# A change to a kernel

A Trainium2 kernel in raw Bass. Each change is traced through the code before it is run; then its result is given, and at the end why.

## The inputs

From the reference program:

~~~python
D_MODEL = 1024
BATCH = 1
SEQ = 256
DEPTH = 1
D_RNN = 1024
RNN_BLOCKS = 16
RNN_BLOCK = D_RNN // RNN_BLOCKS
CONV_W = 4
RGLRU_C = 8.0
N_HEADS = 8
HEAD_DIM = 64
V_DIM = 2 * HEAD_DIM
ATT_QK = N_HEADS * 2 * HEAD_DIM
ATT_V = N_HEADS * V_DIM
Q_BLOCK = 128
N_BRANCH = 2
D_IN = 2 * D_RNN + 2 * ATT_QK + ATT_V + N_BRANCH * D_MODEL
NUM_BUCKETS = 32
MAX_EXACT = NUM_BUCKETS // 2
MAX_DISTANCE = 128
N_EXPERTS = 32
TOP_K = 4
D_FF = D_MODEL
SWIGLU_LIMIT = 7.0
SWIGLU_ALPHA = 1.702
MOE_BLOCK = 128
EPS = 1e-6
NEG_INF = -1e30
kernel_name = 'hybrid_rglru_diffattn_moe_block'
_drawn_inputs = setup_inputs
def setup_inputs(seed: int = 0) -> dict:
    key = jax.random.key(seed)
    ks = jax.random.split(key, 32)
    L = DEPTH
    def nrm(k, shape, scale):
        return jax.random.normal(k, shape, jnp.float32) * scale
    a0 = jax.random.uniform(ks[9], (L, D_RNN), jnp.float32, 0.9, 0.999)
    return {
        'x': nrm(ks[0], (BATCH, SEQ, D_MODEL), 1.0),
        'norm_mix_g': 1.0 + nrm(ks[1], (L, D_MODEL), 0.05),
        'w_in': nrm(ks[2], (L, D_MODEL, D_IN), D_MODEL ** -0.5),
        'conv_w': nrm(ks[3], (L, CONV_W, D_RNN), CONV_W ** -0.5),
        'conv_b': nrm(ks[4], (L, D_RNN), 0.02),
        'w_rg_a': nrm(ks[5], (L, RNN_BLOCKS, RNN_BLOCK, RNN_BLOCK), RNN_BLOCK ** -0.5),
        'b_rg_a': nrm(ks[6], (L, RNN_BLOCKS, RNN_BLOCK), 0.02),
        'w_rg_x': nrm(ks[7], (L, RNN_BLOCKS, RNN_BLOCK, RNN_BLOCK), RNN_BLOCK ** -0.5),
        'b_rg_x': nrm(ks[8], (L, RNN_BLOCKS, RNN_BLOCK), 0.02),
        'lru_lambda': jnp.log(a0) - jnp.log1p(-a0),
        'diff_lambda_q1': nrm(ks[10], (L, HEAD_DIM), 0.1),
        'diff_lambda_k1': nrm(ks[11], (L, HEAD_DIM), 0.1),
        'diff_lambda_q2': nrm(ks[12], (L, HEAD_DIM), 0.1),
        'diff_lambda_k2': nrm(ks[13], (L, HEAD_DIM), 0.1),
        'subln_g': 1.0 + nrm(ks[14], (L, V_DIM), 0.05),
        'rel_bias_table': nrm(ks[15], (NUM_BUCKETS, N_HEADS), 0.3),
        'w_proj_rnn': nrm(ks[16], (L, D_RNN, D_MODEL), D_RNN ** -0.5),
        'w_proj_att': nrm(ks[17], (L, ATT_V, D_MODEL), ATT_V ** -0.5),
        'w_out': nrm(ks[18], (L, D_MODEL, D_MODEL), D_MODEL ** -0.5),
        'norm_ffn_g': 1.0 + nrm(ks[19], (L, D_MODEL), 0.05),
        'w_router': nrm(ks[20], (L, D_MODEL, N_EXPERTS), D_MODEL ** -0.5),
        'b_router': nrm(ks[21], (L, N_EXPERTS), 0.01),
        'w_gate_e': nrm(ks[22], (L, N_EXPERTS, D_MODEL, D_FF), D_MODEL ** -0.5),
        'b_gate_e': nrm(ks[23], (L, N_EXPERTS, D_FF), 0.02),
        'w_up_e': nrm(ks[24], (L, N_EXPERTS, D_MODEL, D_FF), D_MODEL ** -0.5),
        'b_up_e': nrm(ks[25], (L, N_EXPERTS, D_FF), 0.02),
        'w_down_e': nrm(ks[26], (L, N_EXPERTS, D_FF, D_MODEL), D_FF ** -0.5),
        'b_down_e': nrm(ks[27], (L, N_EXPERTS, D_MODEL), 0.02),
        'norm_final_g': 1.0 + nrm(ks[28], (D_MODEL,), 0.05),
    }
def setup_inputs(seed=0):
    import zlib
    import numpy as np
    out = dict(_drawn_inputs(seed))
    spreads = {}
    factors = {'b_rg_a': 20.541,
     'b_rg_x': 14.037,
     'diff_lambda_q1': 4.374,
     'b_gate_e': 6.717,
     'b_up_e': 8.0,
     'b_down_e': 6.354,
     'b_router': 2.73}
    for name, (base, spread) in spreads.items():
        noise = np.random.default_rng([zlib.crc32(name.encode()), seed]).standard_normal(out[name].shape)
        drawn = base * np.exp(spread * noise) if base else spread * noise
        out[name] = __import__('jax').numpy.asarray(drawn.astype(out[name].dtype))
    for name, factor in factors.items():
        out[name] = (out[name] * factor).astype(out[name].dtype)
    return out
~~~

## The kernel

This version passes the check below. Parts that the changes do not touch are left out, as marked.

~~~python
import math
from contextlib import ExitStack
import numpy as np
import concourse.bass as bass
from concourse import mybir
F32 = mybir.dt.float32
BF16 = mybir.dt.bfloat16
I32 = mybir.dt.int32
ALU = mybir.AluOpType
ACT = mybir.ActivationFunctionType
AX_X = mybir.AxisListType.X
P = 128
D = 1024
KC = D // P
T = 256
TT = T // P
H = 8
HD = 64
VD = 128
RB = 64
NBUCKET = 32
NE = 32
# ... lines 23 to 26 left out
AHEAD = 5
BODY = 2
# ... lines 29 to 31 left out
CH = 512
HALF = CH // 2
NQ = 2
HEAD_ROWS = 32
GATE_BANKS = [0, 2, 3, 4, 5, 6, 7, 1]
KQ = KC // NQ
# ... lines 38 to 46 left out
V_CONVW, V_CONVB, V_BA, V_BX, V_LAM, V_SUB, V_FFN = 0, 32, 40, 48, 56, 64, 65
NV = 73
COLUMN = {"xr": 0, "gr": D, "q": 2 * D, "k": 3 * D, "v": 4 * D, "g0": 5 * D, "g1": 6 * D}
# ... lines 50 to 64 stand in the diff
    return unit(BLOCKED[j], n) + 1
def block_out(j, n):
    return unit("k") + (2 * j + n if j < 4 else 4 + j + n)
# ... lines 68 to 74 stand in the diff
    for m in range(DIFFS):
        n = T - 1 - m
# ... lines 77 to 85 left out
gate_inputs_loaded conv_swapped_mid conv_swapped_high bias_tables_loaded
lambda_vectors_loaded bias_tile_loaded last_steps_loaded first_steps_loaded steps_ahead_loaded low_half_then_late_tables_loaded
# ... lines 88 to 100 stand in the diff
weight_ready table_turned table_out jobs_ready late_columns_done job_table_ready
low_scaled low_sums_ready result_squared result_std result_inverse fin_high fin_first_low fin_last_low""".split()
# ... lines 103 to 105 left out
def hybrid_block(nc, A, out):
    with ExitStack() as ctx:
# ... lines 108 to 112 left out
        WU = sb("w_up_sb", [P, KC, D])
        WD = sb("w_down_sb", [P, KC, D])
        wst = WD[:, :, :].rearrange("p a n -> p (a n)").rearrange("p (s k n) -> p s k n", s=2, k=KC)
        arena = sb("arena", [P, 12, 2048])
        def tile(n, a=KC, off=0, size=2048):
            return arena[:, n, off:off + size].rearrange("p (a b) -> p a b", a=a)
        hT = tile(0)
# ... lines 120 to 130 left out
        qT = tile(7)
# ... lines 132 to 201 left out
        last = [ctx.enter_context(nc.psum_tensor(f"bank{i}", [P, 512], F32)) for i in (6, 7)]
        bank = edge + [two[:, n, :] for two in both for n in range(2)] + last
        def halves(ps):
            return ps[:, :].rearrange("p (a b) -> p a b", a=2)
        def quarters(ps):
            return ps[:, :].rearrange("p (a b) -> p a b", a=4)
# ... lines 208 to 216 left out
        token_sums = [WU[:, 0:2, :].rearrange("p a n -> p (a n)")[:, n * CH:(n + 1) * CH].rearrange("p (k t) -> p k t", k=KQ)
# ... lines 218 to 223 left out
        DQ = [wst[:, n // 2, n % 2 * KQ:(n % 2 + 1) * KQ, :] for n in range(4)]
        UQ = WU[:, 2:4, :].rearrange("p a n -> p (a n)").rearrange("p (k n) -> p k n", k=KQ)
        EQ, OQ, VQ = tile(8, KQ), tile(0, KQ), tile(10, KQ)
        xr_blocks, xr_two = (DQ[0], DQ[2], DQ[1], DQ[3]), EQ
        blocks_at = [(WQ[0], WQ[1], WQ[2], DQ[0]), (WQ[0], WQ[3], DQ[3], DQ[2]),
                     (WQ[0], DQ[1], WQ[1], DQ[0]), (WQ[0], WQ[3], DQ[2], UQ),
                     (DQ[0], DQ[1], DQ[3], DQ[2]), (DQ[0], VQ, EQ, DQ[3])]
        sums_at = [(WQ[1], EQ, UQ, DQ[1]), (WQ[3], WQ[2], EQ, UQ), (DQ[1], DQ[3], WQ[2], EQ), (WQ[3], WQ[1], DQ[3], WQ[2]),
                   (DQ[1], EQ, UQ, OQ), (VQ, DQ[1], UQ, OQ)]
        block_tile = [kT, xrT, iT, rT, xcT, xcT]
# ... lines 234 to 244 stand in the diff
        s = {n: sem(n) for n in SIGNALS}
        job = {n: sem(f"job_{n}") for n in JOB_SIGNALS}
        chunk_loaded = [sem("chunk_loaded_0"), sem("chunk_loaded_1")]
        half_loaded = [[sem(f"ring_{n}_loaded_{q}") for q in range(NQ)] for n in range(RING)]
        quarter_loaded = [[sem(f"{name}_quarter_{q}_loaded") for q in range(NQ)] for name in ("first_down", "next_up")]
        last_down_loaded = [[sem(f"last_down_{b}_loaded_{q}") for q in range(NQ)] for b in range(2)]
# ... lines 251 to 256 stand in the diff
        def pair_slot(i, x):
            m = 6 * i + x
# ... lines 259 to 270 left out
        def _(eng):
            eng.dma_start(hn[:, 0, :], A["x"][0, 0:P, :]).then_inc(x_loaded[0], 16)
            eng.dma_start(gain[:, :], A["norm_mix_g"].rearrange("l (c p) -> (l c) p", p=P)).then_inc(s["gain_then_block_21_loaded"], 16)
            for b in (0, 2, 1, 3):
                rows, col = b // 2 * CH, COLUMN["xr"] + b % 2 * CH
                src = A["w_in"][0][rows:rows + CH, col:col + CH].rearrange("(k p) n -> p k n", p=P)
                if b == 0:
                    eng.dma_start(xr_blocks[0][:, 0:2], src[:, 0:2]).then_inc(xr_loaded[0], 16)
                    eng.dma_start(hn[:, 1, :], A["x"][0, P:T, :]).then_inc(x_loaded[1], 16)
# ... lines 280 to 282 left out
            def chunk(i):
                m, c = STREAM[i]
                w, col = A["w_in"][0], COLUMN[m] + c * CH
                src = w[:, col:col + CH].rearrange("(k p) n -> p k n", p=P)
                place = value_low if m == "v" else wst[:, c]
                eng.dma_start(place, src).then_inc(chunk_loaded[i % 2], 16)
# ... lines 289 to 308 left out
            for g, name in enumerate(["w_rg_a", "w_rg_x"]):
                for half in range(2):
                    src = A[name][0].rearrange("(n b) c d -> b c n d", b=2)[half]
                    rows = half ^ g
# ... lines 313 to 328 left out
            def expert_load(m, slot, q, expert):
                if m == "w_down_e":
                    rows = D // NQ
                    src = A[m][0][expert, q * rows:(q + 1) * rows, :].rearrange("a (p k) n -> p (a k) n", p=P)
                else:
                    src = A[m][0][expert, :, :].rearrange("a (p k) n -> p (a k) n", p=P)[:, q * KQ:(q + 1) * KQ, :]
                eng.dma_start(ring[slot][:, q * KQ:(q + 1) * KQ, :], src).then_inc(half_loaded[slot][q], 16)
            def quarter_load(m, slot, first, expert, done):
                if m == "w_down_e":
                    q = first // KQ
                    src = A[m][0][expert, q * CH:(q + 1) * CH, :].rearrange("a (p k) n -> p (a k) n", p=P)
                    src = src[:, first % KQ:first % KQ + 2, :]
                else:
                    src = A[m][0][expert, :, :].rearrange("a (p k) n -> p (a k) n", p=P)[:, first:first + 2, :]
# ... lines 343 to 349 stand in the diff
                                  xcT[half * RB:(half + 1) * RB, first:last, :]).then_inc(swapped, 16)
# ... lines 351 to 356 stand in the diff
                if m == "w_down_e":
                    q = first // KQ
                    src = A[m][0][expert, q * CH:(q + 1) * CH, :].rearrange("(p k) n -> p k n", p=P)
                    src = src[:, first % KQ:last - q * KQ, :]
                else:
                    src = A[m][0][expert, :, :].rearrange("(p k) n -> p k n", p=P)[:, first:last, :]
                eng.dma_start(ring[slot][:, first:last, :], src).then_inc(done, 16)
            def apart(x, m, expert, done):
                k, place = step_apart[x]
                src = A[m][0][expert, :, :].rearrange("(p k) n -> p k n", p=P)
                eng.dma_start(place, src[:, k, :]).then_inc(done, 16)
            def block_load(j, b):
                m = BLOCKED[j]
                w = A[{"prnn": "w_proj_rnn", "patt": "w_proj_att"}[m] if j >= 4 else "w_in"][0]
                rows, col = b // 2 * CH, (COLUMN[m] if j < 4 else 0) + b % 2 * CH
                eng.wait_ge(block_loaded[b], 16 * (j + 1))
                eng.dma_start(blocks_at[j][b], w[rows:rows + CH, col:col + CH].rearrange("(k p) n -> p k n", p=P)
# ... lines 374 to 377 left out
            swap_halves(2, 4, s["conv_swapped_high"])
# ... lines 379 to 395 stand in the diff
            eng.wait_ge(s["sums_ready"], block_sums(0, 3))
# ... lines 397 to 486 left out
            def load_quarters(i, x, expert, used, early):
                for q in range(NQ):
# ... lines 489 to 491 left out
                    first, last = q * KQ + 2, KC - 1 if q else KQ
# ... lines 493 to 517 left out
            first = expert_of(more * (2 * BODY) + 2 * AHEAD)
            second = expert_of(more * (2 * BODY) + (2 * AHEAD + 1))
# ... lines 520 to 523 left out
            for q in range(NQ):
                place_free(more, AHEAD, 4, q)
                rows = A["w_down_e"][0][first, q * CH:(q + 1) * CH, :].rearrange("a (p k) n -> p (a k) n", p=P)
# ... lines 527 to 530 left out
            for h in range(2):
                for q in range(NQ):
                    rows = A["w_down_e"][0][second, q * CH:(q + 1) * CH, h * CH:(h + 1) * CH].rearrange("a (p k) n -> p (a k) n", p=P)
# ... lines 534 to 548 left out
        def _(eng):
# ... lines 550 to 577 left out
            for m in range(3):
                done = 1 + 4 * m
# ... lines 580 to 600 left out
        def _(eng):
            eng.wait_ge(s["identity_ready"], 2)
            eng.activation(st[:, 0, 3:4], ident[:, 0:1], ACT.Sqrt)
            def norm_low(t):
                eng.wait_ge(s["norm_turned"], 2 * t + 1)
                for c in range(KC // 2):
                    eng.activation(hT[:, c, t * P:(t + 1) * P], bank[2 + 2 * t][:, c * P:(c + 1) * P],
                                   ACT.Copy, scale=gainT[:, c:c + 1]
                                   ).then_inc(s["norm_low_ready"], 1)
            for t in range(TT):
                eng.wait_ge(x_loaded[t], 16)
                eng.activation(tile(2 + t)[:, 0:4, :].rearrange("p a b -> p (a b)"), hn[:, t, :], ACT.Square,
                               scale=D ** -0.5, accum_out=small[:, t, 0:1]).then_inc(s["x_squared"], 1)
                eng.wait_ge(s["x_ms"], t + 1)
                eng.activation(small[:, t, 3:4], small[:, t, 2:3], ACT.Sqrt).then_inc(s["x_std"], 1)
                if t == 0:
                    eng.wait_ge(s["rows_ready"], 1)
                    norm_low(0)
# ... lines 619 to 631 stand in the diff
                if j == 4:
                    eng.wait_ge(s["rnn_ready"], 1)
                if j == 5:
                    eng.wait_ge(s["prnn_gated"], 4)
                eng.wait_ge(s["unit_done"], block_done(j, 0))
                eng.activation(block_quarters[j][2], quarters(block_bank(j, 0)), ACT.Copy
                               ).then_inc(s["unit_out"], 1)
            def block_first_quarter_out(j):
                eng.wait_ge(s["unit_done"], block_done(j, 2))
                ps = quarters(block_bank(j, 2))
# ... lines 642 to 645 left out
                ins.then_inc(s["unit_out"], 1)
            def block_tanh(j):
                g = block_tile[j]
                eng.wait_ge(s["parts_ready"], block_parts(j, 5))
                eng.activation(g[:, 0:KQ, P:T], g[:, 0:KQ, P:T], ACT.Tanh, scale=0.5)
                eng.activation(g[:, KQ:KC, :], g[:, KQ:KC, :], ACT.Tanh, scale=0.5).then_inc(s["tanh_ready"], 1)
            eng.wait_ge(s["unit_done"], xr_done(2))
            eng.activation(xr_quarters[0], quarters(xr_bank[2]), ACT.Copy).then_inc(s["unit_out"], 6)
            eng.wait_ge(s["softplus_in"], 1)
            eng.activation(sp[:, 1, :], sp[:, 0, :], ACT.Exp, scale=-1.0).then_inc(s["softplus_exp"], 1)
            eng.wait_ge(s["unit_done"], unit("v") + 1)
            eng.activation(part_one, bank[2][:, :], ACT.Copy).then_inc(s["unit_out"], 1)
            eng.wait_ge(s["unit_done"], unit("v", 3) + 1)
            eng.activation(part_five, bank[5][:, :], ACT.Copy).then_inc(s["unit_out"], 7)
            eng.activation(st[:, 0, 3:4], ident[:, 0:1], ACT.Sigmoid)
            eng.wait_ge(s["rows_ready"], 2)
            for n in range(KC):
                eng.wait_ge(s["gates_done"], n + 1)
                for b in range(2):
                    g, c = n % 2, 2 * CONV_ORDER[n // 2] + b
                    col = (V_BA, V_BX)[g] + c
# ... lines 667 to 672 stand in the diff
            for c in range(KC):
                eng.activation(xrT[:, c, :], rT[:, c, :], ACT.Exp, scale=sp[:, 4, c:c + 1]
# ... lines 675 to 690 stand in the diff
                b = h % 2
                eng.wait_ge(s["scores_ready"], h + 1)
# ... lines 693 to 695 left out
            def weights_out(h):
# ... lines 697 to 699 left out
                eng.activation(wT[:, :], bank[6][:, 0:384], ACT.Copy).then_inc(s["weights_out"], 1)
# ... lines 701 to 745 left out
            for n, (t, lo, wide) in enumerate(PIECES):
                part = x2[:, t, lo:lo + wide]
# ... lines 748 to 766 left out
            def one_pair(it, i, another=True):
# ... lines 768 to 775 left out
                def output_out(b):
                    ps = bank[1 if b else 3]
# ... lines 778 to 824 left out
        def _(eng):
# ... lines 826 to 831 left out
            def norm_high(t):
                eng.wait_ge(s["norm_turned"], 2 * t + 2)
                for c in range(KC // 2, KC):
                    eng.tensor_scalar(hT[:, c, t * P:(t + 1) * P], bank[3 + 2 * t][:, (c - 4) * P:(c - 3) * P],
                                      gainT[:, c:c + 1], None, ALU.mult
                                      ).then_inc(s["norm_high_ready"], 1)
            for t in range(TT):
                eng.wait_ge(s["x_squared"], t + 1)
                eng.tensor_scalar(small[:, t, 2:3], small[:, t, 0:1], EPS, None, ALU.add).then_inc(s["x_ms"], 1)
                eng.wait_ge(s["x_std"], t + 1)
                link(eng.reciprocal(small[:, t, 4:5], small[:, t, 3:4]))
                eng.tensor_scalar(hn[:, t, :], hn[:, t, :], small[:, t, 4:5], None, ALU.mult
                                  ).then_inc(s["x_normed"], 1)
# ... lines 845 to 849 left out
            first, second = hT[:, :, 0:P], hT[:, :, P:T]
            xr_11, xr_12, xr_21, xr_22 = xr_blocks
            norm_high(1)
            eng.wait_ge(xr_loaded[0], 16)
            eng.wait_ge(xr_loaded[1], 16)
# ... lines 855 to 875 stand in the diff
            def xr_part(n, out, part, done):
                eng.wait_ge(s["unit_done"], xr_done(n))
                if done:
                    eng.wait_ge(s["parts_ready"], done)
                eng.tensor_tensor(out, part, quarters(xr_bank[n]), ALU.add).then_inc(s["parts_ready"], 1)
            eng.wait_ge(s["unit_out"], 1)
# ... lines 882 to 895 left out
            eng.wait_ge(chunk_loaded[0], 32)
            eng.wait_ge(chunk_loaded[1], 32)
            eng.tensor_tensor(weight_sums[0], high[:, 0:KQ], low[:, 0:KQ], ALU.subtract).then_inc(s["sums_ready"], 1)
# ... lines 899 to 923 left out
            eng.tensor_tensor(weight_sums[2], high[:, KQ:KC], high[:, 0:KQ], ALU.subtract).then_inc(s["sums_ready"], 1)
            eng.wait_ge(s["conv_ready"], 4)
            eng.wait_ge(s["unit_out"], unit("v") + 1)
            eng.wait_ge(s["unit_done"], unit("v", 1) + 1)
            eng.tensor_tensor(vS[:, 0, 0:CH], part_one, bank[3][:, :], ALU.add).then_inc(s["parts_ready"], 1)
            eng.wait_ge(s["unit_done"], unit("v", 4) + 1)
            eng.tensor_tensor(part_two_sum, part_one, bank[6][:, :], ALU.add).then_inc(s["parts_ready"], 1)
            eng.wait_ge(s["unit_out"], unit("v", 1) + 1)
            eng.wait_ge(s["parts_ready"], PARTS_OF_XR + 2)
            eng.tensor_tensor(part_sum, part_two_sum, part_five, ALU.add).then_inc(s["parts_ready"], 1)
            eng.wait_ge(s["parts_ready"], PARTS_OF_XR + 3)
            eng.tensor_tensor(vS[:, 0, CH:D], part_sum, bank[4][:, :], ALU.add).then_inc(s["parts_ready"], 1)
            eng.wait_ge(s["parts_ready"], PARTS_OF_XR + 4)
            eng.wait_ge(s["unit_done"], unit("v", 7) + 1)
            eng.tensor_tensor(part_sum, part_two_sum, bank[1][:, :], ALU.add).then_inc(s["parts_ready"], 1)
# ... lines 939 to 944 stand in the diff
            link(eng.tensor_tensor(sp[:, 2, :], sp[:, 1, :], sp[:, 3, :], ALU.mult))
# ... lines 946 to 956 left out
            eng.wait_ge(s["lambda_vectors_loaded"], 64)
# ... lines 958 to 963 stand in the diff
            link(eng.tensor_scalar(lam[:, 6:7], pvT[:, V_SUB:V_SUB + 1], 1.0 - LAM_INIT, None, ALU.mult))
            def block_sum(j, n):
                b11, b12, b21, b22 = blocks_at[j]
                one, two, three, four = sums_at[j]
                if n == 0:
                    eng.wait_ge(block_loaded[0], 16 * (j + 2))
                    eng.wait_ge(block_loaded[1], 16 * (j + 2))
                    ins = eng.tensor_tensor(one, b12, b11, ALU.subtract)
                if n == 1:
# ... lines 973 to 978 stand in the diff
                    if j > 0:
                        eng.wait_ge(s["unit_done"], block_done(j - 1, (0, 1, 1, 1, 6, 3)[j]))
                    else:
                        eng.wait_ge(s["parts_ready"], PARTS_OF_VALUE)
                    eng.wait_ge(s["sums_ready"], block_sums(j, 2))
                    ins = eng.tensor_tensor(three, two, b11, ALU.subtract)
                if n == 3:
                    eng.wait_ge(block_loaded[2], 16 * (j + 2))
# ... lines 987 to 993 stand in the diff
                        eng.wait_ge(s["unit_done"], block_done(4, 5))
                    ins = eng.tensor_tensor(four, b21, two, ALU.subtract)
                ins.then_inc(s["sums_ready"], 1)
            def block_part(j, n):
                if n == 0 or n == 2 and j < 4:
                    return
                _, q12, q21, q22 = block_quarters[j]
                done = {1: 0, 2: 1, 3: 1, 4: 2, 5: 3, 6: 4}[n]
                eng.wait_ge(s["unit_done"], block_done(j, n))
                if n == 1:
                    eng.wait_ge(s["unit_out"], block_out(j, 1))
                    if j > 0:
                        eng.wait_ge(s["scan_ready"], 1)
                    if j == 5:
                        eng.wait_ge(s["prnn_gated"], 4)
                else:
                    eng.wait_ge(s["parts_ready"], block_parts(j, done))
                ps = quarters(block_bank(j, n))
                if n == 2:
                    gated(j, 0, ps)
                    return
                out, part = {1: (q12, q21), 3: (q22, q12), 4: (q22, q22), 5: (q21, q12), 6: (q12, q12)}[n]
                eng.tensor_tensor(out, part, ps, ALU.add).then_inc(s["parts_ready"], 1)
                if j >= 4 and n > 3:
                    eng.wait_ge(s["parts_ready"], block_parts(j, n - 1))
                    quarter = {4: 3, 5: 2, 6: 1}[n]
                    gated(j, quarter, block_quarters[j][quarter])
            def gated(j, quarter, part):
                g = block_quarters[j - 2][quarter]
                ins = eng.scalar_tensor_tensor(out=g, in0=g, scalar=1.0, in1=part, op0=ALU.add, op1=ALU.mult)
                if j == 4:
                    ins.then_inc(s["prnn_gated"], 1)
                    return
                link(ins)
                eng.wait_ge(s["prnn_gated"], 4)
                merged = block_quarters[2][quarter]
                eng.tensor_tensor(merged, merged, g, ALU.add).then_inc(s["merged"], 1)
            def token_sum(j, n):
                ready, base = (s["rnn_ready"], 1) if j == 4 else (s["att_ready"], 4)
                first, second = block_tokens[j][:, :, 0:P], block_tokens[j][:, :, P:T]
                sums = block_token_sums[j]
                eng.wait_ge(ready, base if n in (0, 2) else base + n // 2 + 1)
# ... lines 1036 to 1039 left out
                a, b, op = ((second[:, 0:KQ], second[:, KQ:KC], ALU.add), (sums[0], first[:, 0:KQ], ALU.subtract),
                            (first[:, 0:KQ], second[:, 0:KQ], ALU.subtract), (first[:, KQ:KC], sums[1], ALU.subtract))[n]
                eng.tensor_tensor(sums[n], a, b, op).then_inc(ready, 1)
            def scan(channels):
                for c in channels:
# ... lines 1045 to 1066 stand in the diff
            block_sum(1, 2)
            block_part(0, 4)
            block_sum(1, 3)
            block_part(0, 5)
            block_part(0, 6)
# ... lines 1072 to 1162 left out
            for copy in range(3):
                rows = slice(copy * NE, (copy + 1) * NE)
# ... lines 1165 to 1174 left out
            def mix(n):
                t, lo, wide = PIECES[n]
                eng.wait_ge(s["out_done"], n + 1)
                part = x2[:, t, lo:lo + wide]
# ... lines 1179 to 1222 left out
            def input_in(q, ps, done, first=0, count=KQ):
                scale = g2T[:, q * KQ + first:q * KQ + first + count].rearrange("p (c a) -> p c a", a=1).to_broadcast([P, count, P])
# ... lines 1225 to 1298 left out
            def one_pair(it, i, another=True):
# ... lines 1300 to 1320 left out
                first = iota_slot[:, :].rearrange("p (a b) -> p a b", a=2)
# ... lines 1322 to 1367 left out
        def _(eng):
# ... lines 1369 to 1377 left out
            def turn(src, t, ready, turned):
                for half in range(2):
                    eng.wait_ge(ready[half], t + 1)
# ... lines 1381 to 1385 left out
            def xr_product(n):
                ps = xr_bank[n]
                xr_11, xr_12, xr_21, xr_22 = xr_blocks
                if n in (0, 2, 6):
                    eng.wait_ge(xr_loaded[{0: 0, 2: 2, 6: 3}[n]], 16)
                if n == 2:
# ... lines 1392 to 1398 stand in the diff
                    eng.wait_ge(s["parts_ready"], 2)
                if n == 5:
                    eng.wait_ge(s["unit_out"], 7)
                tokens, w = ((hT[:, 0:KQ, 0:P], xr_11), (token_sums[1], xr_two), (hT[:, KQ:KC, 0:P], xr_21),
                             (token_sums[2], xr_11), (token_sums[0], xr_12), (hT[:, KQ:KC, P:T], xr_21),
                             (token_sums[3], xr_22))[n]
                for i in range(KQ * KQ):
# ... lines 1406 to 1410 left out
                    if n == 0 and f == 0:
                        eng.wait_ge(s["norm_low_ready"], k + 1)
                    ins = eng.matmul(ps[:, f * P:(f + 1) * P], w[:, k, f * P:(f + 1) * P], tokens[:, k, :],
                                     start=(n not in (2, 6) and i == 0), stop=(k == KQ - 1), skip_group_check=True)
                ins.then_inc(s["unit_done"], 1)
            turn(hn, 0, [s["x_normed"]] * 2, s["norm_turned"])
            xr_product(0)
# ... lines 1418 to 1443 stand in the diff
            eng.wait_ge(s["constants_ready"], 1)
# ... lines 1445 to 1449 left out
            def value_product(lhsT, w, ps, count=1):
# ... lines 1451 to 1453 left out
            first, second, low, high = hT[:, :, 0:P], hT[:, :, P:T], value_low, value_high
            eng.wait_ge(chunk_loaded[0], 32)
# ... lines 1456 to 1459 left out
            eng.wait_ge(chunk_loaded[1], 32)
            value_product(token_sums[3], high[:, KQ:KC], bank[4])
            eng.wait_ge(s["sums_ready"], SUMS_OF_XR + 1)
            eng.wait_ge(s["parts_ready"], 4)
# ... lines 1464 to 1469 left out
            eng.wait_ge(s["parts_ready"], 5)
            value_product(token_sums[2], weight_sums[2], bank[1], 2)
            eng.wait_ge(s["gate_inputs_loaded"], 96)
            eng.wait_ge(s["unit_out"], unit("v", 7) + 1)
            eng.wait_ge(s["parts_ready"], PARTS_OF_XR + 4)
            for n in range(KC // 2):
# ... lines 1476 to 1478 left out
                if n == 3:
                    eng.wait_ge(s["parts_ready"], PARTS_OF_XR + 6)
                for b in range(2):
                    c = 2 * CONV_ORDER[n] + b
                    for g, turned in enumerate((xcT, xcS)):
                        for half in range(2):
                            rows = slice((half ^ g) * RB, (half ^ g) * RB + RB)
                            ins = eng.matmul(bank[GATE_BANKS[2 * n + g]][half * RB:(half + 1) * RB, b * T:(b + 1) * T],
                                             gate_blocks[rows, g * KC + c, :], turned[rows, c, :],
# ... lines 1488 to 1497 stand in the diff
                b11, _, b21, b22 = blocks_at[j]
# ... lines 1499 to 1505 stand in the diff
                        eng.wait_ge(s["head_out" if n else "weights_out"], H)
                    else:
                        eng.wait_ge(s["parts_ready"], block_parts(3, 5))
                elif n == 2:
                    eng.wait_ge(s["unit_out"], block_out(j, 1))
                elif n == 4 and j == 4:
                    eng.wait_ge(s["prnn_gated"], 1)
                elif n == 4 and j < 4:
                    eng.wait_ge(s["unit_out"], block_out(j, 2))
                elif n == 5 or n == 6 or j < 5:
                    eng.wait_ge(s["parts_ready"], block_parts(j, {3: 1, 5: 2, 6: 3}[n]))
# ... lines 1517 to 1528 left out
                tokens, w = ((a[:, 0:KQ, 0:P], b11), (sums[1], two), (a[:, KQ:KC, 0:P], b21), (sums[2], three),
                             (sums[0], one), (a[:, KQ:KC, P:T], four), (sums[3], b22))[n]
                for f in range(KQ):
                    for k in range(KQ):
                        ins = eng.matmul(ps[:, f * P:(f + 1) * P], w[:, k, f * P:(f + 1) * P], tokens[:, k, :],
                                         start=(n in (0, 1, 3, 4) and f == 0 and k == 0), stop=(k == KQ - 1),
                                         skip_group_check=True)
# ... lines 1536 to 1589 left out
            for n in range(4):
                rows = slice(n * HEAD_ROWS, (n + 1) * HEAD_ROWS)
                eng.matmul(bank[2 + n][:, :], ones[rows, 0:P], orr[rows], start=True, stop=True
# ... lines 1593 to 1595 left out
            for n in range(7):
                block_product(5, n)
# ... lines 1598 to 1604 stand in the diff
                    eng.wait_ge(s["mask_ready"], 1)
                for k in range(KC):
# ... lines 1607 to 1610 left out
                    ins = eng.matmul(bank[n % 2][:, 0:wide], iT[:, k, t * P:(t + 1) * P],
                                     out_weights[c][:, k, lo - c * CH:lo - c * CH + wide], start=(k == 0), stop=(k == KC - 1))
                ins.then_inc(s["out_done"], 1)
# ... lines 1614 to 1749 left out
            for copy in range(3):
                rows = slice(copy * NE, (copy + 1) * NE)
# ... lines 1752 to 1916 left out
~~~

## The check

Each version is built for the chip and then run in the instruction-level simulator with its race detector on. The run must end, and the outputs must be finite and agree with the reference within bounds. A version can fail by a data race, a semaphore race, a deadlock, NaN or inf, wrong values, a read of memory that it has not written, or a refusal by the build. The simulator fills memory that was never written with NaN and refuses most reads of bytes that still belong to an earlier tile.

## Change 1, to the kernel above

~~~diff
--- before.py
+++ after.py
@@ -50,15 +50,20 @@
 BLOCKED = ["k", "gr", "g0", "g1", "prnn", "patt"]
 STREAM = [(m, c) for m in ["xr", "v", "q"] for c in range(D // CH)]
 XR_ORDER = (0, 2, 4, 1, 3, 6, 5)
+Q_ORDER = (0, 4, 2, 1, 3, 5, 6)
 CONV_ORDER = (2, 3, 0, 1)
 UNITS = [("xr", 0, n) for n in XR_ORDER]
-UNITS += [(m, c, b) for m, c in STREAM[2:] for b in range(4 if m == "v" else 2)]
+UNITS += [(m, c, b) for m, c in STREAM[2:4] for b in range(4)]
+UNITS += [("q", 0, n) for n in Q_ORDER]
 UNITS += [(m, 0, n) for m in BLOCKED for n in range(7)]
 SUMS_OF_XR, PARTS_OF_XR = 6, 6
 SUMS_OF_VALUE, PARTS_OF_VALUE = SUMS_OF_XR + 4, PARTS_OF_XR + 7
+PARTS_OF_QUERY = PARTS_OF_VALUE + 6
 PIECES = [(0, 0, CH), (0, CH, CH), (1, 0, CH), (1, CH, CH // 2), (1, CH + CH // 2, CH // 2)]
 def unit(name, n=0):
     return [i for i, (m, _, _) in enumerate(UNITS) if m == name][n]
+def q_done(n):
+    return unit("q") + Q_ORDER.index(n) + 1
 def xr_done(n):
     return XR_ORDER.index(n) + 1
 def block_done(j, n):
@@ -68,7 +73,7 @@
 def block_sums(j, n):
     return SUMS_OF_VALUE + 4 * j + n
 def block_parts(j, n):
-    return PARTS_OF_VALUE + 5 * j + n
+    return PARTS_OF_QUERY + 5 * j + n
 def bucket_onehot():
     out = np.zeros((NBUCKET + 1, DIFFS), np.float32)
     half = NBUCKET // 2
@@ -88,13 +93,13 @@
 final_norm_loaded
 fourth_then_early_quarter_loaded first_quarters_used  x_again_loaded residual_copied out_stored
 warm_tile_ready identity_ready constants_ready bias_rows_cleared bias_row_terms triangle_ready job_tiles_cleared
-token_sums_ready x_squared x_ms x_std x_normed norm_turned norm_low_ready norm_high_ready
+token_then_query_sums_ready x_squared x_ms x_std x_normed norm_turned norm_low_ready norm_high_ready
 sums_ready parts_ready bias_vector_done lambda_sums_ready lambda_exps_ready softplus_in
 softplus_exp softplus_ready conv_ready gates_done gates_out decay_ready multiplier_in
 multiplier_ready scan_ready gelu_square gelu_in tanh_ready rnn_ready
 scores_done scores_ready exps_done weights_ready weights_turned weights_out head_done head_out
 heads_squared heads_summed heads_scaled heads_std att_ready merged mixed
-unit_done unit_out prnn_gated out_loaded_0 out_loaded_1 out_done router_scaled
+unit_done unit_out prnn_gated query_b12_then_out_0_loaded query_b22_then_out_1_loaded out_done router_scaled
 mixed_squared mixed_ms mixed_std ffn_turned ffn_low_out ffn_high_out
 logits_done top_ready route_exps mask_ready slots_done slot_columns_ready early_selection counts_done overflow_ready ends_done
 first_gathered first_input
@@ -234,11 +239,15 @@
         block_tokens = [hT, hT, hT, hT, yrT, yaT]
         att_sums = [arena[:, 7, n * CH:(n + 1) * CH].rearrange("p (k t) -> p k t", k=KQ) for n in range(4)]
         block_token_sums = [token_sums] * 5 + [att_sums]
+        query_11, query_12, query_21, query_22 = DQ[0], EQ, DQ[1], tile(9, KQ)
+        query_one, query_two, query_three, query_four = EQ, DQ[2], DQ[3], DQ[1]
+        query_bank = [bank[n] for n in (0, 3, 0, 4, 2, 5, 2)]
+        query_quarters = [qT[:, n * KQ:(n + 1) * KQ, ::-1][:, :, t * P:(t + 1) * P] for t in range(TT) for n in range(2)]
         xr_bank = [bank[n] for n in (0, 4, 0, 5, 1, 0, 1)]
         xr_quarters = [xrT[:, n * KQ:(n + 1) * KQ, t * P:(t + 1) * P] for t in range(TT) for n in range(2)]
         def block_bank(j, n):
             if j < 4:
-                return bank[(unit(BLOCKED[j], n) - unit("q")) % 2]
+                return bank[(unit(BLOCKED[j], n) - unit("k")) % 2]
             return bank[6 + n % 2] if j == 4 else bank[(0, 1, 0, 2, 3, 2, 3)[n]]
         block_quarters = [[g[:, n * KQ:(n + 1) * KQ, t * P:(t + 1) * P] for t in range(TT) for n in range(2)] for g in block_tile]
         scratch = nc.dram_tensor("bias_scratch", (H, DIFFS), F32, kind="Internal").ap()
@@ -251,6 +260,7 @@
         dve_order = sem("dve_order")
         x_loaded = [s["x_0_then_block_11_loaded"], s["x_1_then_block_12_loaded"]]
         xr_loaded = [s["first_then_block_22_loaded"], chunk_loaded[0], chunk_loaded[1], s["fourth_then_early_quarter_loaded"]]
+        out_loaded = [s["query_b12_then_out_0_loaded"], s["query_b22_then_out_1_loaded"]]
         block_loaded = x_loaded + [s["gain_then_block_21_loaded"], s["first_then_block_22_loaded"]]
         last_pieces = [last_down_loaded[1] + quarter_loaded[0], quarter_loaded[1] + half_loaded[4]]
         ODD_SLOT = {1: 1, 3: 3, 5: 4}
@@ -343,7 +353,7 @@
                 eng.dma_start(ring[slot][:, first:first + 2, :], src).then_inc(done, 16)
             def out_chunk(c):
                 eng.dma_start(out_weights[c], A["w_out"][0][:, c * CH:(c + 1) * CH].rearrange("(k p) n -> p k n", p=P)
-                              ).then_inc(s[f"out_loaded_{c}"], 16)
+                              ).then_inc(out_loaded[c], 16)
             def swap_halves(first, last, swapped):
                 for half in range(2):
                     eng.dma_start(xcS[(1 - half) * RB:(2 - half) * RB, first:last, :],
@@ -351,6 +361,10 @@
             eng.wait_ge(s["unit_done"], xr_done(5))
             eng.wait_ge(chunk_loaded[0], 32)
             chunk(4)
+            for b, place in ((1, query_12), (3, query_22)):
+                rows, col = b // 2 * CH, COLUMN["q"] + CH
+                eng.dma_start(place, A["w_in"][0][rows:rows + CH, col:col + CH].rearrange("(k p) n -> p k n", p=P)
+                              ).then_inc(out_loaded[b // 2], 16)
             eng.wait_ge(s["conv_ready"], 2)
             swap_halves(4, 8, s["gate_inputs_loaded"])
             def steps(m, slot, first, last, expert, done):
@@ -379,17 +393,17 @@
             eng.wait_ge(s["unit_done"], unit("v", 7) + 1)
             block_load(0, 0)
             block_load(0, 1)
-            chunk(5)
             block_load(0, 2)
             block_load(1, 1)
-            eng.wait_ge(s["unit_done"], unit("q", 1) + 1)
+            eng.wait_ge(s["unit_done"], q_done(0))
+            eng.wait_ge(s["token_then_query_sums_ready"], 7)
             block_load(0, 3)
             eng.wait_ge(s["bias_rows_cleared"], 1)
             for copy in range(3):
                 rows = slice(copy * NE, (copy + 1) * NE)
                 for m, name in enumerate(["b_gate_e", "b_up_e", "b_down_e"]):
                     eng.dma_start(brow[rows, m, :], A[name][0]).then_inc(s["low_half_then_late_tables_loaded"], 16)
-            eng.wait_ge(s["unit_done"], unit("q", 3) + 1)
+            eng.wait_ge(s["unit_done"], q_done(3))
             block_load(1, 3)
             block_load(1, 2)
             eng.wait_ge(s["unit_done"], block_done(0, 0))
@@ -619,13 +633,6 @@
             eng.wait_ge(s["unit_done"], xr_done(0))
             eng.activation(xr_quarters[2], quarters(xr_bank[0]), ACT.Copy).then_inc(s["unit_out"], 1)
             norm_low(1)
-            def unit_out(u):
-                m, c, b = UNITS[u]
-                ps = bank[(u - unit("q")) % 2]
-                f = 4 * c + 2 * b
-                eng.wait_ge(s["unit_done"], u + 1)
-                eng.wait_ge(s["gates_done"], KC)
-                eng.activation(qT[:, f:f + 2, ::-1], halves(ps), ACT.Copy, scale=HD ** -0.5).then_inc(s["unit_out"], 1)
             def block_one_out(j):
                 if j == 1:
                     eng.wait_ge(s["scan_ready"], 1)
@@ -667,6 +674,9 @@
                     ins = eng.activation((rT, iT)[g][:, c, :], bank[GATE_BANKS[n]][:, b * T:(b + 1) * T], ACT.Sigmoid,
                                          bias=pvT[:, col:col + 1])
                 ins.then_inc(s["gates_out"], 1)
+            eng.wait_ge(s["gates_done"], KC)
+            eng.wait_ge(s["unit_done"], q_done(0))
+            eng.activation(query_quarters[2], quarters(query_bank[0]), ACT.Copy, scale=HD ** -0.5).then_inc(s["unit_out"], 1)
             eng.wait_ge(s["softplus_ready"], 1)
             eng.wait_ge(s["conv_ready"], 4)
             eng.wait_ge(s["gates_out"], KC)
@@ -675,16 +685,14 @@
                                ).then_inc(s["decay_ready"], 1)
             eng.wait_ge(s["lambda_sums_ready"], 2)
             eng.activation(lam[:, 2:4], lam[:, 0:2], ACT.Exp).then_inc(s["lambda_exps_ready"], 1)
-            unit_out(unit("q"))
             eng.wait_ge(s["bias_tile_loaded"], 32)
             for c in range(KC):
                 eng.activation(yrT[:, c, :], rT[:, c, :], ACT.Tanh, scale=sp[:, 5, c:c + 1]
                                ).then_inc(s["decay_ready"], 1)
-            unit_out(unit("q", 1))
+            eng.wait_ge(s["unit_done"], q_done(2))
+            eng.activation(query_quarters[0], quarters(query_bank[2]), ACT.Copy, scale=HD ** -0.5).then_inc(s["unit_out"], 6)
             eng.wait_ge(s["multiplier_in"], 1)
             eng.activation(rT[:, :, :], rT[:, :, :], ACT.Sqrt).then_inc(s["multiplier_ready"], 1)
-            for n in range(2, 4):
-                unit_out(unit("q", n))
             block_one_out(0)
             block_first_quarter_out(0)
             def exps(h):
@@ -855,21 +863,21 @@
             eng.tensor_tensor(xr_12[:, 0:2], xr_12[:, 0:2], xr_11[:, 0:2], ALU.subtract).then_inc(s["sums_ready"], 1)
             eng.wait_ge(s["norm_low_ready"], KC)
             eng.wait_ge(s["norm_high_ready"], KC)
-            eng.tensor_tensor(token_sums[0], second[:, 0:KQ], second[:, KQ:KC], ALU.add).then_inc(s["token_sums_ready"], 1)
+            eng.tensor_tensor(token_sums[0], second[:, 0:KQ], second[:, KQ:KC], ALU.add).then_inc(s["token_then_query_sums_ready"], 1)
             eng.wait_ge(s["low_half_then_late_tables_loaded"], 16)
             eng.tensor_tensor(xr_12[:, 2:KQ], xr_12[:, 2:KQ], xr_11[:, 2:KQ], ALU.subtract).then_inc(s["sums_ready"], 1)
-            eng.wait_ge(s["token_sums_ready"], 1)
-            eng.tensor_tensor(token_sums[1], token_sums[0], first[:, 0:KQ], ALU.subtract).then_inc(s["token_sums_ready"], 1)
+            eng.wait_ge(s["token_then_query_sums_ready"], 1)
+            eng.tensor_tensor(token_sums[1], token_sums[0], first[:, 0:KQ], ALU.subtract).then_inc(s["token_then_query_sums_ready"], 1)
             eng.wait_ge(xr_loaded[3], 16)
             eng.wait_ge(s["sums_ready"], 2)
             for k in (0, 2):
                 eng.tensor_tensor(xr_two[:, k:k + 2], xr_22[:, k:k + 2], xr_12[:, k:k + 2], ALU.subtract
                                   ).then_inc(s["sums_ready"], 1)
-            eng.tensor_tensor(token_sums[2], first[:, 0:KQ], second[:, 0:KQ], ALU.subtract).then_inc(s["token_sums_ready"], 1)
+            eng.tensor_tensor(token_sums[2], first[:, 0:KQ], second[:, 0:KQ], ALU.subtract).then_inc(s["token_then_query_sums_ready"], 1)
             eng.wait_ge(s["unit_done"], xr_done(0))
             eng.wait_ge(s["sums_ready"], 4)
             eng.tensor_tensor(xr_11, xr_two, xr_11, ALU.subtract).then_inc(s["sums_ready"], 1)
-            eng.tensor_tensor(token_sums[3], first[:, KQ:KC], token_sums[1], ALU.subtract).then_inc(s["token_sums_ready"], 1)
+            eng.tensor_tensor(token_sums[3], first[:, KQ:KC], token_sums[1], ALU.subtract).then_inc(s["token_then_query_sums_ready"], 1)
             eng.wait_ge(s["unit_done"], xr_done(2))
             eng.tensor_tensor(xr_21, xr_21, xr_two, ALU.subtract).then_inc(s["sums_ready"], 1)
             _, xr_q12, xr_q21, xr_q22 = xr_quarters
@@ -939,6 +947,9 @@
             eng.wait_ge(s["parts_ready"], PARTS_OF_XR + 5)
             eng.tensor_tensor(vS[:, 1, 0:CH], part_sum, bank[7][:, :], ALU.add).then_inc(s["parts_ready"], 1)
             eng.tensor_tensor(vS[:, 1, CH:D], part_sum, part_five, ALU.add).then_inc(s["parts_ready"], 1)
+            eng.wait_ge(chunk_loaded[0], 48)
+            eng.wait_ge(out_loaded[0], 16)
+            eng.tensor_tensor(query_one, query_12, query_11, ALU.subtract).then_inc(s["token_then_query_sums_ready"], 1)
             eng.wait_ge(s["softplus_exp"], 1)
             link(eng.tensor_scalar(sp[:, 2, :], sp[:, 1, :], 2.0, None, ALU.add))
             link(eng.reciprocal(sp[:, 3, :], sp[:, 2, :]))
@@ -958,6 +969,20 @@
             for n in range(2):
                 link(eng.tensor_tensor(lamv[:, 2 * n, :], lamv[:, 2 * n, :], lamv[:, 2 * n + 1, :], ALU.mult))
                 eng.reduce_sum(lam[:, n:n + 1], lamv[:, 2 * n, :], AX_X).then_inc(s["lambda_sums_ready"], 1)
+            eng.wait_ge(out_loaded[1], 16)
+            eng.wait_ge(s["unit_done"], unit("v", 7) + 1)
+            eng.wait_ge(s["token_then_query_sums_ready"], 5)
+            eng.tensor_tensor(query_two, query_22, query_one, ALU.subtract).then_inc(s["token_then_query_sums_ready"], 1)
+            eng.wait_ge(s["token_then_query_sums_ready"], 6)
+            eng.tensor_tensor(query_three, query_two, query_11, ALU.subtract).then_inc(s["token_then_query_sums_ready"], 1)
+            eng.wait_ge(s["unit_done"], q_done(2))
+            eng.tensor_tensor(query_four, query_21, query_two, ALU.subtract).then_inc(s["token_then_query_sums_ready"], 1)
+            _, query_q12, query_q21, query_q22 = query_quarters
+            def query_part(n, out, part, done):
+                eng.wait_ge(s["unit_done"], q_done(n))
+                eng.wait_ge(s["parts_ready"], PARTS_OF_VALUE + done)
+                eng.scalar_tensor_tensor(out=out, in0=quarters(query_bank[n]), scalar=HD ** -0.5, in1=part, op0=ALU.mult,
+                                         op1=ALU.add).then_inc(s["parts_ready"], 1)
             eng.wait_ge(s["lambda_exps_ready"], 1)
             link(eng.tensor_tensor(lam[:, 4:5], lam[:, 3:4], lam[:, 2:3], ALU.subtract))
             link(eng.tensor_scalar(lam[:, 5:6], lam[:, 4:5], -LAM_INIT, None, ALU.add))
@@ -973,6 +998,8 @@
                     eng.wait_ge(block_loaded[3], 16 * (j + 2))
                     if j > 0:
                         eng.wait_ge(s["unit_done"], block_done(j - 1, 4 if j == 5 else 2))
+                    else:
+                        eng.wait_ge(s["unit_done"], q_done(4))
                     eng.wait_ge(s["sums_ready"], block_sums(j, 1))
                     ins = eng.tensor_tensor(two, b22, one, ALU.subtract)
                 if n == 2:
@@ -987,7 +1014,7 @@
                     if j > 0:
                         eng.wait_ge(s["unit_done"], block_done(j - 1, 3))
                     else:
-                        eng.wait_ge(s["unit_done"], unit("q", 1) + 1)
+                        eng.wait_ge(s["unit_done"], q_done(5))
                     if j == 4:
                         eng.wait_ge(s["unit_done"], block_done(3, 6))
                     if j == 5:
@@ -1045,22 +1072,28 @@
                     ins = eng.tensor_tensor_scan(yrT[:, c, :], xrT[:, c, :], iT[:, c, :], 0.0, ALU.mult, ALU.add)
                 return ins
             block_sum(0, 0)
+            eng.wait_ge(s["unit_out"], unit("q") + 1)
+            query_part(1, query_q12, query_q21, 0)
+            query_part(4, query_q22, query_q12, 1)
             eng.wait_ge(s["gates_out"], KC)
             eng.wait_ge(s["gates_done"], KC)
             link(eng.tensor_tensor(iT[:, :, :], iT[:, :, :], xcT[:, :, :], ALU.mult))
+            query_part(3, query_q22, query_q22, 2)
+            query_part(3, query_q21, query_q12, 1)
             eng.wait_ge(s["decay_ready"], KC)
             link(eng.tensor_tensor(xcT[:, :, :], xrT[:, :, :], xrT[:, :, :], ALU.mult))
+            query_part(5, query_q21, query_q21, 4)
+            block_sum(0, 1)
             eng.wait_ge(s["decay_ready"], 2 * KC)
             eng.scalar_tensor_tensor(out=rT[:, :, :], in0=xcT[:, :, :], scalar=1.0, in1=yrT[:, :, :],
                                      op0=ALU.add, op1=ALU.mult).then_inc(s["multiplier_in"], 1)
-            block_sum(0, 1)
+            query_part(6, query_q12, query_q12, 4)
+            block_sum(0, 2)
             eng.wait_ge(s["multiplier_ready"], 1)
             link(eng.tensor_tensor(iT[:, :, :], iT[:, :, :], rT[:, :, :], ALU.mult))
-            block_sum(0, 2)
+            block_part(0, 1)
             block_sum(0, 3)
-            scan(range(0, 6))
-            block_part(0, 1)
-            scan(range(6, KC)).then_inc(s["scan_ready"], 1)
+            scan(range(KC)).then_inc(s["scan_ready"], 1)
             block_sum(1, 0)
             block_sum(1, 1)
             block_part(0, 3)
@@ -1392,7 +1425,7 @@
                     eng.wait_ge(s["unit_out"], 1)
                     eng.wait_ge(s["norm_high_ready"], KC // 2)
                 if n in (4, 1, 3, 6):
-                    eng.wait_ge(s["token_sums_ready"], {4: 1, 1: 2, 3: 3, 6: 4}[n])
+                    eng.wait_ge(s["token_then_query_sums_ready"], {4: 1, 1: 2, 3: 3, 6: 4}[n])
                 if n in (4, 1, 3, 5):
                     eng.wait_ge(s["sums_ready"], {4: 1, 1: 3, 3: 5, 5: 6}[n])
                 if n == 6:
@@ -1418,26 +1451,6 @@
             turn(hn, 1, [s["x_normed"]] * 2, s["norm_turned"])
             for n in (2, 4, 1):
                 xr_product(n)
-            def product(u, rhs=None, lhsT=None, ready=None):
-                m, c, b = UNITS[u]
-                i = STREAM.index((m, c))
-                if b == 0:
-                    eng.wait_ge(chunk_loaded[i % 2], 16 * (i // 2 + 1))
-                eng.wait_ge(s["unit_out"], u - 1)
-                w = wst[:, i % 2]
-                ps = bank[(u - unit("q")) % 2]
-                if rhs is not None:
-                    for n in range(2):
-                        for k in range(KC):
-                            if ready is not None and n == 0:
-                                eng.wait_ge(*ready(k))
-                            ins = eng.matmul(ps[:, n * T:(n + 1) * T], w[:, k, (2 * b + n) * P:(2 * b + n + 1) * P],
-                                             rhs[:, k, :], start=(k == 0), stop=(k == KC - 1))
-                else:
-                    for k in range(KC):
-                        ins = eng.matmul(ps[:, :], lhsT[:, k, b * P:(b + 1) * P], w[:, k, :],
-                                         start=(k == 0), stop=(k == KC - 1))
-                ins.then_inc(s["unit_done"], 1)
             eng.wait_ge(s["rows_ready"], 1)
             eng.wait_ge(s["vectors_loaded"], 16 * 7)
             eng.transpose(bank[7][:, 0:NV], pv[:, :], ident[0:NV, 0:NV]).then_inc(s["rows_turned"], 1)
@@ -1488,10 +1501,38 @@
                                              start=True, stop=True)
                         if b == 1:
                             ins.then_inc(s["gates_done"], 1)
-            for n in range(4):
-                if n < 2:
-                    eng.wait_ge(s["gates_out"], KC if n else 1)
-                product(unit("q") + n, rhs=hT)
+            def query_product(n):
+                ps = query_bank[n]
+                tokens, w = ((first[:, 0:KQ], query_11), (token_sums[1], query_two), (first[:, KQ:KC], query_21),
+                             (token_sums[2], query_three), (token_sums[0], query_one), (second[:, KQ:KC], query_four),
+                             (token_sums[3], query_22))[n]
+                for f in range(KQ):
+                    for k in range(KQ):
+                        ins = eng.matmul(ps[:, f * P:(f + 1) * P], w[:, k, f * P:(f + 1) * P], tokens[:, k, :],
+                                         start=(n not in (2, 6) and f == 0 and k == 0), stop=(k == KQ - 1),
+                                         skip_group_check=True)
+                ins.then_inc(s["unit_done"], 1)
+            eng.wait_ge(chunk_loaded[0], 48)
+            eng.wait_ge(s["gates_out"], 1)
+            query_product(0)
+            eng.wait_ge(s["gates_out"], 2)
+            eng.wait_ge(s["token_then_query_sums_ready"], 5)
+            query_product(4)
+            eng.wait_ge(s["unit_out"], unit("q") + 1)
+            query_product(2)
+            eng.wait_ge(s["gates_out"], 3)
+            eng.wait_ge(s["token_then_query_sums_ready"], 6)
+            query_product(1)
+            eng.wait_ge(s["gates_out"], 4)
+            eng.wait_ge(s["token_then_query_sums_ready"], 7)
+            query_product(3)
+            eng.wait_ge(s["gates_out"], 5)
+            eng.wait_ge(s["token_then_query_sums_ready"], 8)
+            query_product(5)
+            eng.wait_ge(out_loaded[1], 16)
+            eng.wait_ge(s["parts_ready"], PARTS_OF_VALUE + 2)
+            query_product(6)
+            eng.wait_ge(s["gates_out"], KC)
             def block_product(j, n):
                 u = unit(BLOCKED[j], n)
                 ps = block_bank(j, n)
@@ -1499,7 +1540,7 @@
                 one, two, three, four = sums_at[j]
                 if n < 2:
                     if j == 0:
-                        eng.wait_ge(s["unit_out"], u - 1)
+                        eng.wait_ge(s["unit_out"], unit("k"))
                     elif j < 4:
                         eng.wait_ge(s["parts_ready"], block_parts(j - 1, n + 4))
                     elif j == 4:
@@ -1598,7 +1639,7 @@
             def out_product(n, between={}):
                 t, lo, wide = PIECES[n]
                 c = lo // CH
-                eng.wait_ge(s[f"out_loaded_{c}"], 16)
+                eng.wait_ge(out_loaded[c], 32)
                 if n >= 2:
                     eng.wait_ge(s["mixed"], n - 1)
                 if n == 3:
~~~

### Trace

1. Inventory, in diff order.
- `Q_ORDER`, seven `q` units, `PARTS_OF_QUERY`, `q_done`; `block_parts` shifts.
- `token_sums_ready` and `out_loaded_*` are renamed and shared.
- Query operands sit in DQ[0..3], EQ and tile(9); products use banks 0, 3, 0, 4, 2, 5, 2; quarters are reversed views of qT.
- `block_bank` parity counts from `k`; `out_loaded` is a list.
- Sync: two query loads are added, `chunk(5)` goes, block-load waits change.
- ACT: `unit_out` goes and two query copies come.
- DVE: four weight sums, six `query_part` calls, new waits in `block_sum`, a reordered scan.
- PE: `product` goes, `query_product` comes, `out_product` waits for 32.

2. Unit numbers. xr takes 0..6, v 7..14, q 15..21, k starts at 22. So `q_done` is 16 (n=0), 17 (4), 18 (2), 19 (1), 20 (3), 21 (5), 22 (6). `unit_out` goes 1+6=7, +1=8, +7=15, then query +1=16 and +6=22. PE waits `unit("q") + 1` = 16 before product 2 and `unit("k")` = 22 before the first k product. These agree.

3. `parts_ready`. PARTS_OF_VALUE is 13. The calls wait 13, 14, 15, 14, 17, 17 and leave 14, 15, 16, 17, 18, 19. PARTS_OF_QUERY is 19, so the block counts line up. The overwrite of q12 by part 6 waits for 17, which covers the read by `query_part(3, query_q21, query_q12, 1)`.

4. Arithmetic. With U = P0+P1, q22 = U+P4+P3, q21 = U+P3+P5 and q12 = U+P4+P6, since product 6 has no start and accumulates on bank 2. q11 is P0+P2 on bank 0. Each PSUM term is scaled once and the SBUF parts are already scaled. Product 5 starts its own bank 5, which is why part 3 is added to q21 separately. The values are those of the xr scheme.

5. Banks. GATE_BANKS is 0, 2, 3, 4, 5, 6, 7, 1. The PE waits `gates_out` 1 for bank 0, 2 for bank 2, 3 for bank 3, 4 for bank 4, 5 for bank 5: each matches. Does product 6 write bank 2 while DVE reads P4? `eng.wait_ge(s["parts_ready"], PARTS_OF_VALUE + 2)` = 15 follows part 4. Does product 2 hit bank 0 during the ACT copy? `unit_out` 16 closes it. The k products use banks 0 and 1 after `unit_out` 22 and `gates_out` 8.

6. Operand legality. `scalar_tensor_tensor` has one PSUM input and one SBUF input, within the Trainium skill's limit (PSUM page) of one PSUM tensor input. Outputs are fp32 in SBUF. The reversed free axis has step -1.

7. Loads in. Chunk 4 fills wst[:,0], thus DQ[0] = query_11 and DQ[1] = query_21, on `chunk_loaded[0]` 48. query_12 goes to EQ and query_22 to tile(9), after `xr_done(5)` = 7, the last xr product, so xr_two in EQ is finished. Other holders of tile(9) stand in omitted lines. DVE waits `out_loaded[0]` 16 before query_one and `out_loaded[1]` 16 before query_two; PE waits the latter before product 6. The output weights then wait for 32 = 16+16.

8. Weight sums on `token_then_query_sums_ready`: 4 tokens, query_one 5, query_two 6, query_three 7, query_four 8. query_one overwrites EQ in place. query_two writes DQ[2] after v 7; query_three writes DQ[3]; query_four writes DQ[1] in place after `q_done(2)` = 18, and product 2 is the last PE reader of query_21. PE waits 5, 6, 7, 8 before products 4, 1, 3, 5.

9. Reuse by `block_sum(0, n)`. n=1 writes EQ: readers are product 4 (`q_done(4)` waited) and query_two (completed, as DVE waited 6). n=3 writes DQ[1]: product 5, `q_done(5)` waited. n=2 writes UQ, not a query operand.

10. Reuse by loads. `block_load(0, 3)` writes DQ[0] = query_11. Readers: product 0, query_one, query_three. Waits: `q_done(0)` and sums 7. Closed.

11. `block_load(1, 3)`: `blocks_at[1]` is (WQ[0], WQ[3], DQ[3], DQ[2]), so b=3 overwrites DQ[2] = query_two. Its readers are product 1 on PE, and on DVE both `query_three = query_two - query_11` (7) and `eng.tensor_tensor(query_four, query_21, query_two, ALU.subtract)` (8). The gate is `eng.wait_ge(s["unit_done"], q_done(3))` = 20. Does 20 imply 8?
Product 3 is preceded on PE by waits for 7 and `gates_out` 4; the wait for 8 stands after it, before product 5. So 20 implies 7 only. Among the sync queue's other waits are sums 7, `bias_rows_cleared` 1 and `block_loaded[3]` 32, the last implying only that load (0, 3) landed.

12. Could `bias_rows_cleared` carry the order? Its producer is not printed. On DVE, the lines after query_four up to the block 1 sums show no such increment, and block_sum(1, 1) itself needs load (1, 3); a DVE increment must lie earlier, which orders nothing for a later read. `gates_out` and `unit_out` 16 come from ACT lines before the query_four read. query_four needs only 18, so it would usually run during product 1, before 20, but this is timing, not order. If DVE were late, PE could run products 1 and 3 with sums 7 already present and the DMA could replace DQ[2] under the read. The other load there, `block_load(1, 2)` into DQ[3] = query_three, has only product 3 as reader and is closed by 20.

13. Liveness. ACT's first query copy needs `gates_done` 8 and 16; product 2 follows it; DVE's query_four wait for 18 depends on neither `softplus_ready` nor later DVE work. Softplus is published before it. The second copy lies before the `multiplier_in` wait and needs only 18. DVE reaches `block_part(0, 1)` after `multiplier_ready`, as ACT reaches `block_one_out(0)` after the square root. No cycle appears.

14. Weighing. Counts, banks, values and liveness hold on the printed lines. What remains is the unordered pair of step 11: the DVE read of DQ[2] by query_four against the DMA write by `block_load(1, 3)`. The race detector is forecast to report it even when timing is benign. The residual doubt is an order carried by an omitted line.

Verdict before the run: it fails with a data race (chance of passing: 15 in 100).

### Result

The version failed with a data race.

~~~text
RaceCondition: Single-core race (core 0)
WRITE(w_down_sb) without proper synchronization with prior op READ(w_down_sb) which is DVE instruction #104, but this WRITE is only synchronized with DVE instructions through #103. The current op is SDMA packets on HWDGE queue of SP (qSPDynamicHW) engines 0,1,2,3,4,5,6,7,8,9,10,11,12,13,14,15 (#55 on engine 0).
Prior Instruction I-1435 : DVE TensorTensor wait:S[unit_done]>=18 out=[dt.float32@w_down_sb_set+2048:[[8192, 128], [1, 2048]]] in=[dt.float32@w_down_sb_set+2048:[[8192, 128], [1, 2048]], dt.float32@w_down_sb_set+4096:[[8192, 128], [1, 2048]]] op=AluOpType.subtract  update:S[token_then_query_sums_ready]++1
Current Instruction I-128 :  SP DMACopy wait:S[first_then_block_22_loaded]>=32 out=[dt.float32@w_down_sb_set+4096:[[8192, 128], [512, 4], [1, 512]]] in=[dt.float32@in_w_in_set+3671552:[[7168, 128], [917504, 4], [1, 512]]] queue=qSPDynamicHW mode=Copy oob_is_err=True cce_op=AluOpType.bypass single_packet=False ant_dge_precooked=True  update:S[first_then_block_22_loaded]+=16
~~~

## Trying a fix

Steps 11 and 14 found this. DVE #104 (I-1435) is query_four reading DQ[2] at w_down_sb_set+4096. SP I-128 is block_load(1, 3), ordered only through #103, query_three. The load must also wait for token_then_query_sums_ready 8, query_four's own increment.

~~~diff
--- before.py
+++ after.py
@@ -405,4 +405,5 @@
                     eng.dma_start(brow[rows, m, :], A[name][0]).then_inc(s["low_half_then_late_tables_loaded"], 16)
             eng.wait_ge(s["unit_done"], q_done(3))
+            eng.wait_ge(s["token_then_query_sums_ready"], 8)
             block_load(1, 3)
             block_load(1, 2)
~~~

Count 8 arrives when query_four completes, so its read of DQ[2] precedes the DMA write, while unit_done 20 still covers the PE readers of DQ[2] and DQ[3]. The increment needs unit_done 18 and nothing from this load or a later one, so no cycle should arise. No count or space changes. The remaining risk is a second race in an omitted line, for example on tile(9), that this failure hid. Chance of passing: 85 in 100.

The patched version passed the check.

The pass confirms that the added wait orders the load behind `query_four`, and that no second race showed; the patched version was not run on a chip. It cures the fault. It also holds `block_load(1, 2)`, which needs only 20, behind `query_four`; the loads after the next SP wait, `block_done(0, 0)`, were behind it already, since that count comes after product 5. "must also wait" is too strong: `unit_done` 21 implies count 8. No other printed place needs mending.

## Why change 1 failed

The deciding rule comes from the code and the message: a write needs a chain of waits from every earlier reader of its bytes on another engine. Before the change the second half of `wst` held `chunk(5)`, whose printed query readers were PE products, covered by `unit("q", 3) + 1`. The overview page of the Trainium skill says engines synchronise only through semaphores, so a late DVE on a chip could read `gr` weights in place of `query_two`. How often this would happen was not measured.

The trace in hindsight. The forecast of failure was right, and steps 11 and 14 decided it. Step 12 left one doubt, an order carried by the unprinted producer of `bias_rows_cleared`; the message settles it, since the write is synchronised with DVE only through #103. Step 7 left other holders of `tile(9)` to omitted lines, and step 13's claim on softplus partly rests on them too; the pass of the patched version shows no failure there in the simulator. That pass also agrees with step 12's reading that `block_load(1, 2)` is closed by 20, but does not test it alone, since the added wait stands before that load too.

To carry over. When weight operands that only PE read gain derived sums made on DVE, check every reload of those buffers against the last DVE reader as well: gate the reload on that DVE increment itself, or on any signal ordered after it, such as a PE product whose own wait covers it, and keep the last PE reader covered too.
